# A change to a kernel

A Trainium2 kernel in raw Bass. Each change is traced through the code before it is run; then its result is given, and at the end why.

## The inputs

From the reference program:

~~~python
D_MODEL = 1024
BATCH = 1
SEQ = 256
DEPTH = 1
DEC_BATCH = 8
DEC_SEQ = 1
PAST_LEN = 2048
PAGE_SIZE = 128
D_CONV = D_MODEL
CONV_W = 3
D_SSM = D_MODEL
SSM_H = 16
SSM_GROUPS = D_SSM // SSM_H
STATE_N = 64
DT_MIN = 0.001
DT_MAX = 0.1
N_EXPERTS = 64
TOP_K = 8
N_ROUTE_GROUPS = 8
TOPK_GROUPS = 4
D_EXPERT = 256
D_SHARED = 256
ROUTED_SCALE = 2.5
LN_EPS = 1e-5
ALPHA = (2.0 * DEPTH) ** 0.25
BETA = (8.0 * DEPTH) ** -0.25
D_IN = 3 * D_CONV + D_SSM + 2 * D_MODEL
kernel_name = "hybrid_shortconv_s5_moe_decode_step"
F32 = jnp.float32
~~~

The reference program's inputs, by name, type and shape:

~~~text
x_prompt: float32 [1, 256, 1024]
x_sample: float32 [8, 1, 1024]
state_conv: float32 [1, 8, 2, 1024]
state_ssm_re: float32 [1, 8, 64, 64]
state_ssm_im: float32 [1, 8, 64, 64]
w_in: float32 [1, 1024, 6144]
b_in: float32 [1, 6144]
conv_w: float32 [1, 3, 1024]
w_conv_out: float32 [1, 1024, 1024]
a_re: float32 [1, 64, 64]
a_im: float32 [1, 64, 64]
log_dt: float32 [1, 64]
ssm_b_re: float32 [1, 64, 64, 16]
ssm_b_im: float32 [1, 64, 64, 16]
ssm_c_re: float32 [1, 64, 16, 64]
ssm_c_im: float32 [1, 64, 16, 64]
ssm_d: float32 [1, 1024]
w_glu: float32 [1, 1024, 1024]
b_glu: float32 [1, 1024]
w_ssm_out: float32 [1, 1024, 1024]
w_o: float32 [1, 1024, 1024]
ln1_g: float32 [1, 1024]
ln1_b: float32 [1, 1024]
w_router: float32 [1, 1024, 64]
router_bias: float32 [1, 64]
w_gate: float32 [1, 64, 1024, 256]
w_up: float32 [1, 64, 1024, 256]
w_down: float32 [1, 64, 256, 1024]
ws_gate: float32 [1, 1024, 256]
ws_up: float32 [1, 1024, 256]
ws_down: float32 [1, 256, 1024]
ln2_g: float32 [1, 1024]
ln2_b: float32 [1, 1024]
~~~

## The kernel

This version passes the check below. Parts that the changes do not touch are left out, as marked.

~~~python
from contextlib import ExitStack
import numpy as np
import concourse.bass as bass
from concourse import mybir
ALU = mybir.AluOpType
ACT = mybir.ActivationFunctionType
AX = mybir.AxisListType
F32 = mybir.dt.float32
I32 = mybir.dt.int32
BF16 = mybir.dt.bfloat16
P = 128
D = 1024
KC = D // P
LP = 256
NS = 8
T = LP + NS
G, H, N = 64, 16, 64
NT = G * N // P
# ... lines 19 to 23 left out
HC = KC // 2
E = 64
F = 256
FC = F // P
TOPK, RG, TOPG = 8, 8, 4
EG = E // RG
ROUTED_SCALE = 2.5
EPS = 1e-5
ALPHA = 2.0 ** 0.25
TC = 3
US, CG, XC, BG, GA, GB, CONV, GLU, SSM, OUT = (i * KC for i in range(10))
STRIPS = 10 * KC
RING = 4
UNIT = 2
UNITS = NT // UNIT
# ... lines 39 to 49 left out
V_AIM = V_ARE + NT
V_LDT = V_AIM + NT
V_RB = V_LDT + NT
NV = V_RB + E
# ... lines 54 to 60 left out
        self.eng, self.sem, self.n = eng, sem, 0
    def did(self, ins):
        ins.then_inc(self.sem, 1)
        self.n += 1
        return self.n
    def settle(self):
        self.eng.wait_ge(self.sem, self.n)
def build(nc, x_t, w_front, vecs, b_sm, c_sm, h0, conv_state, w_router, w_gu, w_dn,
          o_y, o_conv_p, o_conv_s, o_ssm_p, o_ssm_s):
    with ExitStack() as ctx:
        def sb(name, shape, dt=F32):
            return ctx.enter_context(nc.sbuf_tensor(name, shape, dt))
        def sem(name):
            return ctx.enter_context(nc.semaphore(name))
# ... lines 75 to 82 left out
            assert at <= flat.shape[1], (at, flat.shape)
            return out
        SL = 64
        SLOTS = 4
        PAIRS = E // 2
        BIG = float(1 << 20)
# ... lines 89 to 96 stand in the diff
        ones = sb("ones", [P, P])
        tri = sb("tri", [P, P])
        tri16 = sb("tri16", [P, P], BF16)
        ones16 = sb("ones16", [P, P], BF16)
        mu = sb("mu", [P, 3, T])
        sml = sb("sml", [P, 24, NT])
# ... lines 103 to 105 left out
        xT = sb("xT", [P, KC, T])
        us = sb("us", [P, KC, T])
        cgb = sb("cgb", [P, KC, T])
        xcb = sb("xcb", [P, KC, T])
        bgb = sb("bgb", [P, KC, T])
        ring = sb("ring", [P, RING, KC, P])
        low = sb("low", [P, 6 * D])
        high = sb("high", [P, 2 * NT * T + 4096 + 2 * NT * SEG + NT * ROW + 2 * NT * 32 + 2 * NT * NS])
        b_in_sm, bb, bT = carve(low[:], (2, NT, 32), (2, NT, 32), (2, KC, P))
        prod_odd, = carve(low[:], (2, 4, UNIT * LP))
        gab, gbb = carve(low[:], (KC, T), (KC, T))
        xt, prod, cosT, sinT, decay, cS, h0s = carve(
            high[:], (2, NSEG, NT, ROW), (2, 4, UNIT * LP), (NT, SEG), (NT, SEG), (NT, ROW), (2, NT, 32), (2, NT, NS))
        x_rows, xg, dn_6, y_flat = carve(low[:], (D,), (KC, P), (FC, D), (2 * D,))
        y_terms, = carve(y_flat.bitcast(BF16)[:, 0:3 * D], (3, D))
        _, hT = carve(sml[:].rearrange("p a t -> p (a t)"), (64,), (FC, T))
        sil, wts = carve(mu[:].rearrange("p a t -> p (a t)"), (FC, T), (TC, E))
        hT_sl, h_sl, sil_sl = carve(mu[:].rearrange("p a t -> p (a t)"), (FC, 2 * SL), (F,), (F,))
        gu_ring, dn_ring, y_rest, _, gu_4 = carve(high[:], (SLOTS, KC, 2 * F), (SLOTS, FC, D), (D,), (64,), (KC, 2 * F))
        wr = y_rest[:, 0:KC * E].rearrange("p (k e) -> p k e", k=KC)
        xrow = [y_flat[:, 0:D], y_flat[:, D:2 * D], y_rest]
        scores, rt = carve(xg.rearrange("p k s -> p (k s)"), (TC, E), (4, TC, E))
        top8, cmp, before, scores_t = carve(x_rows, (TC, RG, 8), (TC, RG, RG), (RG, RG), (2 * P,))
        gu_5, = carve(ring[:].rearrange("p s k m -> p (s k m)"), (KC, 2 * F))
        dn_4, = carve(bgb[:].rearrange("p k t -> p (k t)"), (FC, D))
        dn_5, = carve(us[:].rearrange("p k t -> p (k t)"), (FC, D))
        dn_7, = carve(xcb[:].rearrange("p k t -> p (k t)"), (FC, D))
# ... lines 133 to 136 left out
        val_flat, pos, s_flat, iota, pk_flat, small, group, token_no, sw_flat = carve(
            xT[:].rearrange("p k t -> p (k t)"), (TC * E * 3,), (TC, E), (2 * TC * SL,), (2, SL), (TC * E // 2,), (64,), (3, TC, RG), (T,), (T,))
        val, = carve(val_flat.bitcast(BF16), (TC, E, 2, 3))
        S, = carve(s_flat.bitcast(BF16), (2, TC, 2 * SL))
        sw, = carve(sw_flat.bitcast(BF16), (2, T))
        pk, = carve(pk_flat.bitcast(BF16), (TC, E))
        wr_g = y_flat[:, D:D + KC * E].rearrange("p (k e) -> p k e", k=KC)
        HT = T - P
        logits_t = y_flat[:, D + KC * E:D + KC * E + HT]
        sw_last, channel_sum, sw_sums = carve(xT[:].rearrange("p k t -> p (k t)"), (T,), (T,), (2, T))
# ... lines 147 to 152 stand in the diff
        router_bias = sml[:, 23, 0:1]
        psum = ctx.enter_context(nc.psum_tensor("banks", [P, 8, 512], F32))
        Y_BANK = (4, 5)
        X_BANKS = (psum[:, 0:2], psum[:, 2:4], psum[:, 4:6])
        scores_in = psum[:].rearrange("p b f -> p (b f)")[:, 6 * 512 - E:6 * 512 - E + TC * E].rearrange("p (c e) -> p c e", c=TC)
        s_vec, s_b, s_c, s_h0, s_cst = (sem(n) for n in ("vec_loaded", "b_loaded", "c_loaded", "h0_loaded", "cst_loaded"))
        slot_loaded = [sem(f"slot{i}_loaded") for i in range(RING)]
        x_in = [sem(f"x_part{i}_loaded") for i in range(X_PARTS)]
        second_strip = [sem(f"second_strip_half{h}_loaded") for h in range(2)]
        strips_done = sem("strips_done")
        bank_free = [sem(f"bank{i}_free") for i in range(2)]
# ... lines 164 to 170 left out
        scores_cleared = sem("scores_cleared")
# ... lines 172 to 189 left out
        v_ready = sem("v_ready")
        u_ready = sem("u_ready")
        glu_ready = sem("glu_ready")
        m_ready = sem("m_ready")
        conv_stored = sem("conv_stored")
        ssm_stored = sem("ssm_stored")
# ... lines 196 to 201 stand in the diff
        logits_ready = sem("logits_ready")
        scores_ready = sem("scores_ready")
        gained = sem("router_gained")
        bias_out = sem("router_bias_out")
        bias_ready = sem("router_bias_ready")
        logits_scaled = sem("logits_scaled")
# ... lines 208 to 211 left out
        xrow_turned = sem("xrow_turned")
        xrow_ready = sem("xrow_ready")
# ... lines 214 to 217 left out
        iotas_ready = sem("iotas_ready")
# ... lines 219 to 260 left out
        def over_segments(table, k):
            return table[:, UNIT * k:UNIT * k + UNIT].rearrange("p (o t) s -> p o t s", o=1).broadcast_to([P, NSEG, UNIT, SEG])
        def by_segments(ap):
            return ap.rearrange("p t (g s) -> p g t s", s=SEG)
        def half_prod(k, i):
            return (prod, prod_odd)[k // 2 % 2][:, k % 2, i].rearrange("p (g t s) -> p g t s", t=UNIT, s=SEG)
        def sine_product(c, u, r):
            return prod[:, c % 2, 2 * u + r].rearrange("p (g t s) -> p g t s", t=UNIT, s=SEG)
        def prompt_part(r, k):
# ... lines 270 to 275 stand in the diff
            MORE = (6, 5, 5, 6)
            MOST = TURNS + sum(MORE)
            assert 2 + PER_TURN * TURNS == PAIRS and len(MORE) == T // SL
            def n_turns(eng):
                eng.wait_ge(lists_ready, 1)
                return eng.value_load(rounds[0:1, 0:1], min_val=TURNS, max_val=MOST)
            HALVES = [slice(D // 2 * h, D // 2 * (h + 1)) for h in range(2)]
            @block.sync
            def _(sp):
                for i in range(X_PARTS):
                    part = slice(KC // X_PARTS * i, KC // X_PARTS * (i + 1))
                    sp.dma_start(xT[:, part], x_t[:, part]).then_inc(x_in[i], 16)
                    sp.dma_start(ring[:, 0, part], w_front[0, :, P * part.start:P * part.stop]).then_inc(x_in[i], 16)
                    if i == 0:
                        sp.dma_start(vec[:], vecs).then_inc(s_vec, 16)
                for h in range(2):
                    sp.dma_start(ring[:, 1, HC * h:HC * h + HC], w_front[1, :, P * HC * h:P * HC * (h + 1)]).then_inc(second_strip[h], 16)
                sp.dma_start(ring[:, 2], w_front[2]).then_inc(slot_loaded[2], 16)
                sp.dma_start(b_in_sm, b_sm).then_inc(s_b, 16)
                sp.dma_start(ring[:, 3], w_front[3]).then_inc(slot_loaded[3], 16)
                sp.dma_start(h0s, h0).then_inc(s_h0, 16)
                sp.dma_start(cst[:], conv_state).then_inc(s_cst, 16)
                sp.dma_start(cS, c_sm).then_inc(s_c, 16)
                def load_gu(s, w, halves=range(2)):
                    for h in halves:
                        sp.dma_start(gu[s][:, HC * h:HC * h + HC], w[:, HC * 2 * F * h:HC * 2 * F * (h + 1)]).then_inc(gu_in[s][h], 16)
# ... lines 302 to 307 stand in the diff
                        sp.dma_start(o_conv_p, cgb[:, :, LP - 2:LP]).then_inc(conv_stored, 16)
                        sp.dma_start(o_conv_s[:, :, 0], cst[:, :, 1]).then_inc(conv_stored, 16)
                        sp.dma_start(o_conv_s[:, :, 1], cgb[:, :, LP:T]).then_inc(conv_stored, 16)
                    if n == GLU + 2:
                        sp.wait_ge(fin_ready, 4)
                        sp.dma_start(o_ssm_p, sml[:, 18:20]).then_inc(ssm_stored, 16)
# ... lines 314 to 320 stand in the diff
                        if kind == "gu":
                            load_gu(s, w_gu[e])
# ... lines 323 to 328 stand in the diff
                sp.dma_start(dn[5], w_dn[1]).then_inc(dn_in[5], 16)
                sp.wait_ge(x1_scaled, KC)
                sp.dma_start(dn[7], w_dn[6]).then_inc(dn_in[7], 16)
                for c in range(TC):
                    sp.wait_ge(xrow_ready, c + 1)
                    sp.dma_start(x_dram[c * P:c * P + tok[c]], xrow[c][0:tok[c]]).then_inc(rows_stored, 16)
# ... lines 335 to 339 left out
                def refill(it, slots, downs, experts):
                    for h, through in enumerate((gu_mid, gu_done)):
                        sp.wait_ge(through, it + 1)
                        for s, e in zip(slots, experts):
                            sp.dma_start(gu[s][:, HC * h:HC * h + HC], w_gu[bass.ds(e, 1), :, HC * 2 * F * h:HC * 2 * F * (h + 1)].rearrange("o p f -> (o p) f")).then_inc(gu_in[s][h], 16)
# ... lines 345 to 352 left out
                with sp.Fori(0, refills) as q:
                    for k in range(5, 5 + PER_TURN):
                        refill(q * PER_TURN + k, SLOT_PAIRS[k % 3], DOWN_PAIRS[(k + 3) % 6], [(q * (2 * PER_TURN) + (2 * k + 6 + j)) % E for j in range(2)])
# ... lines 356 to 362 left out
            def _(pool):
                st = Steps(pool, pool_own)
                st.did(pool.memset(ones[:], 1.0))
                st.did(pool.memset(ones16[:], 1.0))
                st.settle()
                pool.affine_select(out=ident[:], in_=ones[:], pattern=[[-1, P]], compare_op=ALU.is_equal,
                                   fill=0.0, base=0, channel_multiplier=1).then_inc(ident_ready, 1)
                pool.affine_select(out=tri[:], in_=ones[:], pattern=[[1, P]], compare_op=ALU.is_gt,
# ... lines 371 to 375 left out
                    pool.tensor_tensor(prompt_part(0, k), half_prod(k, 0), half_prod(k, 1), ALU.add)
                    pool.tensor_tensor(prompt_part(1, k), half_prod(k, 2), half_prod(k, 3), ALU.subtract).then_inc(xt_made, 1)
                pool.wait_ge(scanned, 1)
                for r in range(2):
                    pool.tensor_copy(samples(h0s[:, r]), xt[:, r, :, :, SEG:ROW]).then_inc(fin_ready, 1)
                pool.wait_ge(router_loaded, 16)
# ... lines 382 to 396 stand in the diff
                last_x = pool.to_reg(T - 1)
                def gather(u):
                    pool.sem_inc(rows_moved, 1)
                    pool.indirect_dma_start(x_rows, None, x_dram, bass.IndirectOffsetOnAxis(ap=idx[:, u:u + 1], axis=0),
                                            bounds_check=last_x, oob_is_err=False).then_inc(gathered[u], 16)
                for u in range(2):
# ... lines 403 to 415 left out
            def _(act):
                act.wait_ge(before_ready, 1)
                act.activation(tri16[:], tri[:], ACT.Copy).then_inc(tri_ready, 1)
                act.wait_ge(angles_ready, 1)
                act.activation(sml[:, 8:10], sml[:, 8:10], ACT.Sin).then_inc(sines_ready, 1)
                act.wait_ge(s_vec, 16)
                def projected(n, out, func):
                    act.wait_ge(strips_done, n + 1)
                    act.activation(out[:, n % KC], psum[:, 6 + n % 2, 0:T], func,
                                   bias=vec[:, V_BIN + n:V_BIN + n + 1]).then_inc(bank_free[n % 2], 1)
# ... lines 426 to 434 left out
                for n in range(XC, BG):
                    projected(n, xcb, ACT.Identity)
                for n in range(BG, GA):
                    projected(n, bgb, ACT.Identity)
# ... lines 439 to 446 left out
                for n in range(CONV - 1, GLU):
                    if n >= CONV:
                        act.wait_ge(strips_done, n + 1)
                        act.activation(bgb[:, n % KC], psum[:, 6 + n % 2, 0:T], ACT.Copy).then_inc(bank_free[n % 2], 1)
                    for c in range(KC):
                        if GELU_AFTER[c] == n:
                            gelu(c)
                for n in range(GLU, SSM):
                    act.wait_ge(strips_done, n + 1)
# ... lines 456 to 461 stand in the diff
                    act.wait_ge(var_ready, nth + 1)
                    act.activation(mu[:, 1], mu[:, 0], ACT.Abs_reciprocal_sqrt).then_inc(std_ready, 1)
                squares(0, r_)
                act.activation(sml[0:1, 22, 0:1], ones[0:1, 0:1], ACT.Sigmoid)
                act.wait_ge(bias_out, 1)
                act.activation(router_bias, psum[:, 1, 0:1], ACT.Copy).then_inc(bias_ready, 1)
                act.wait_ge(scores_cleared, 1)
                act.wait_ge(bias_ready, 1)
                act.wait_ge(logits_scaled, 2)
                act.activation(scores_t[:, 0:HT], logits_t, ACT.Sigmoid, bias=router_bias).then_inc(scores_ready, 1)
# ... lines 472 to 474 left out
                for c in range(TC):
                    act.wait_ge(xrow_turned, c + 1)
                    act.activation(xrow[c][0:tok[c]], psum[0:tok[c], 2 * (c % 2):2 * (c % 2) + 2].rearrange("p b f -> p (b f)"), ACT.Copy).then_inc(xrow_ready, 1)
                act.wait_ge(picks_ready, 1)
                act.activation(x_rows.rearrange("p (k m) -> p k m", m=P), ones[:].rearrange("p (o m) -> p o m", o=1).broadcast_to([P, KC, P]),
# ... lines 480 to 490 left out
                for n in range(KC):
                    act.activation(acc[:, n], x1[:, n], ACT.Copy, scale=ALPHA).then_inc(acc_ready, 1)
                def visit(it, u, first=False, last=False):
                    act.wait_ge(gu_done, it + 1)
                    if first:
# ... lines 496 to 503 left out
                    if last:
                        act.wait_ge(gain_ready, it + 1)
                        for h, half in enumerate(HALVES):
                            act.wait_ge(last_dn, h + 1)
                            act.activation(y_rest[:, half], psum[:, 4 + h, :], ACT.Copy, scale=gain[:, u]).then_inc(last_rows, 1)
# ... lines 509 to 514 left out
                visit(0, 0, first=True)
# ... lines 516 to 524 left out
            def _(dve):
                st = Steps(dve, dve_own)
                def do(ins):
                    st.did(ins)
                    st.settle()
                V = vec
                a_re, a_im, ldt = (V[:, c:c + NT] for c in (V_ARE, V_AIM, V_LDT))
                S_ = [sml[:, i] for i in range(24)]
# ... lines 533 to 558 left out
                dve.sem_inc(angles_ready, 1)
# ... lines 560 to 576 left out
                def wide(v, m):
                    return v.rearrange("p (t o) -> p t o", o=1).broadcast_to([P, NT, m])
                scratch = prod.rearrange("p a i s -> p (a i s)")
                dve.wait_ge(s_b, 16)
                tmp = scratch[:, 0:NT * 32].rearrange("p (t c) -> p t c", c=32)
# ... lines 582 to 592 left out
                while m < SEG:
                    c0, s0 = cosT[:, :, 0:m], sinT[:, :, 0:m]
                    c1, s1 = cosT[:, :, m:2 * m], sinT[:, :, m:2 * m]
                    pa = scratch[:, 0:NT * m].rearrange("p (t s) -> p t s", s=m)
                    pb = scratch[:, NT * SEG:NT * SEG + NT * m].rearrange("p (t s) -> p t s", s=m)
# ... lines 598 to 614 left out
                q = [scratch[:, i * NT * NS:(i + 1) * NT * NS].rearrange("p (t b) -> p t b", b=NS) for i in range(4)]
# ... lines 616 to 624 left out
                def turned_back(c, r):
                    for j in range(2):
                        k = 2 * c + j
                        at = slice(UNIT * k, UNIT * k + UNIT)
# ... lines 629 to 663 left out
                dve.sem_inc(scanned, 1)
# ... lines 665 to 691 left out
                def convolution():
                    for b in range(2):
                        dve.wait_ge(bank_free[b], BG // 2)
                    dve.wait_ge(s_cst, 16)
                    do(dve.tensor_tensor(cgb[:], cgb[:], xcb[:], ALU.mult))
                    dve.sem_inc(u_ready, 1)
                    def cw(k, n):
                        return V[:, V_CW + k * KC + n:V_CW + k * KC + n + 1]
                    for n in range(KC):
                        st.did(dve.tensor_scalar(xcb[:, n], cgb[:, n], cw(2, n), None, ALU.mult))
                    st.settle()
                    for n in range(KC):
                        st.did(dve.scalar_tensor_tensor(xcb[:, n, 1:LP], cgb[:, n, 0:LP - 1], cw(1, n), xcb[:, n, 1:LP], ALU.mult, ALU.add))
                        st.did(dve.scalar_tensor_tensor(xcb[:, n, LP:T], cst[:, n, 1], cw(1, n), xcb[:, n, LP:T], ALU.mult, ALU.add))
                    st.settle()
                    for n in range(KC):
                        st.did(dve.scalar_tensor_tensor(xcb[:, n, 2:LP], cgb[:, n, 0:LP - 2], cw(0, n), xcb[:, n, 2:LP], ALU.mult, ALU.add))
                        st.did(dve.scalar_tensor_tensor(xcb[:, n, LP:T], cst[:, n, 0], cw(0, n), xcb[:, n, LP:T], ALU.mult, ALU.add))
                    st.settle()
                    for b in range(2):
                        dve.wait_ge(bank_free[b], GA // 2)
                    do(dve.tensor_tensor(xcb[:], xcb[:], bgb[:], ALU.mult))
                    dve.sem_inc(v_ready, 1)
                convolution()
                for c_ in range(KC):
                    if c_ > 1:
                        skip_added(c_ - 2)
                    for k in range(PB // UNIT * c_, PB // UNIT * (c_ + 1)):
                        turned_forward(k)
                for c_ in (KC - 2, KC - 1):
                    skip_added(c_)
# ... lines 723 to 744 stand in the diff
                def deviation(nth):
                    dve.wait_ge(centered, KC * (nth + 1))
                    dve.wait_ge(stat_out, 2 * nth + 2)
                    do(dve.tensor_scalar(mu[:, 0], psum[:, SQUARE_BANK[nth], 0:T], 1.0 / D, EPS, ALU.mult, ALU.add))
                    dve.sem_inc(var_ready, 1)
                    dve.wait_ge(std_ready, nth + 1)
                    do(dve.scalar_tensor_tensor(mu[:, 2], mu[:, 1], -0.5, mu[:, 0], ALU.mult, ALU.mult))
                    do(dve.tensor_tensor(mu[:, 2], mu[:, 2], mu[:, 1], ALU.mult))
                    do(dve.scalar_tensor_tensor(mu[:, 0], mu[:, 2], 1.5, mu[:, 1], ALU.add, ALU.mult))
# ... lines 754 to 770 stand in the diff
                    rows = slice(E * half, E * half + E)
                    dve.tensor_tensor(logits_t[rows], psum[rows, 0, 0:HT], mu[rows, 0, tokens], ALU.mult).then_inc(logits_scaled, 1)
                for n in range(KC):
                    dve.scalar_tensor_tensor(x1[:, n], r_[:, n], vec[:, V_LN + n:V_LN + n + 1], mu[:, 0], ALU.mult, ALU.mult).then_inc(x1_scaled, 1)
                dve.wait_ge(scores_turned, 1)
                rb = vec[:, V_RB:V_RB + E].rearrange("p (o e) -> p o e", o=1).broadcast_to([P, TC, E])
                st.did(dve.tensor_copy(scores, scores_in))
                do(dve.tensor_tensor(biased, scores_in, rb, ALU.add))
                for c in range(TC):
# ... lines 780 to 784 left out
                me = gs.rearrange("p c (g o) -> p c g o", o=1).broadcast_to([P, TC, RG, RG])
                other = gs.rearrange("p c (o g) -> p c o g", o=1).broadcast_to([P, TC, RG, RG])
                earlier = before.rearrange("p (o g) h -> p o g h", o=1).broadcast_to([P, TC, RG, RG])
                do(dve.tensor_tensor(cmp, other, me, ALU.is_equal))
                do(dve.tensor_tensor(cmp, cmp, earlier, ALU.mult))
                do(dve.tensor_reduce(cnt, cmp, AX.X, ALU.add))
                do(dve.tensor_tensor(cmp, other, me, ALU.is_gt))
                do(dve.tensor_reduce(rank, cmp, AX.X, ALU.add))
                do(dve.tensor_tensor(rank, rank, cnt, ALU.add))
                do(dve.tensor_scalar(rank, rank, float(TOPG), GONE, ALU.is_ge, ALU.mult))
                gm = rank.rearrange("p c (g o) -> p c g o", o=1).broadcast_to([P, TC, RG, EG])
                do(dve.tensor_tensor(masked.rearrange("p c (g e) -> p c g e", g=RG), biased.rearrange("p c (g e) -> p c g e", g=RG), gm, ALU.add))
                for c in range(TC):
                    st.did(dve.max(top8[:, c, 0], masked[:, c]))
                st.settle()
                for c in range(TC):
# ... lines 801 to 806 stand in the diff
                dve.sem_inc(picks_ready, 1)
                st.did(dve.tensor_scalar(left, pk, -1000.0, 1000.0, ALU.mult, ALU.add))
# ... lines 809 to 815 stand in the diff
                                      iota[:, u].rearrange("p (c j s) -> p c j s", c=1, j=1).broadcast_to([P, TC, 2, SL]),
                                      p2.rearrange("p c (j s) -> p c j s", s=1).broadcast_to([P, TC, 2, SL]), ALU.is_equal).then_inc(select_ready, 1)
                    dve.wait_ge(select_ready, nth)
                    dve.tensor_scalar(p2, p2, -float(SL), None, ALU.add).then_inc(shifted, 1)
                def number(u, base):
                    dve.wait_ge(dve_idx, base + 2)
                    dve.tensor_scalar(dest[:, u], meta[:, u, 1:2], 0.0, BIG, ALU.is_equal, ALU.mult).then_inc(dve_idx, 1)
                    dve.wait_ge(dve_idx, base + 3)
                    dve.scalar_tensor_tensor(idx[:, u:u + 1], meta[:, u, 1:2], -1.0, dest[:, u], ALU.add, ALU.add).then_inc(idx_ready, 1)
                def indices(u, base):
                    for j in range(2):
# ... lines 827 to 840 stand in the diff
                do(dve.tensor_reduce(cm, over, AX.X, ALU.add))
                st.did(dve.tensor_scalar(rounds[:, 0:1], cm, 1.0, float(TURNS), ALU.mult, ALU.add))
                do(dve.tensor_scalar(rounds[:, 1:2], cm, 1.0, float(TURNS - 1), ALU.mult, ALU.add))
                dve.sem_inc(lists_ready, 1)
                do(dve.tensor_reduce(total, wts, AX.X, ALU.add))
                do(dve.reciprocal(total, total))
                do(dve.tensor_scalar(total, total, ROUTED_SCALE, None, ALU.mult))
                do(dve.tensor_tensor(wts, wts, total.rearrange("p (c o) -> p c o", o=1).broadcast_to([P, TC, E]), ALU.mult))
                for term in range(2):
                    do(dve.tensor_copy(val[:, :, :, 0, term], wts))
                    do(dve.tensor_tensor(wts, wts, val[:, :, :, 0, term], ALU.subtract))
                do(dve.tensor_copy(val[:, :, :, 0, 2], wts))
                dve.sem_inc(weights_ready, 1)
                for u in range(2):
                    dve.wait_ge(weights_out, u + 1)
                    for j in range(2):
                        h = slice(SL * j, SL * j + SL)
                        dve.tensor_reduce(meta[h, u, 0:1], psum[h, 6, 3 * j:3 * j + 3], AX.X, ALU.add).then_inc(weights_read, 1)
# ... lines 859 to 865 left out
                def add(n, first, bank):
                    dve.wait_ge(combined, first + (n + 1))
# ... lines 868 to 900 left out
                dve.sem_inc(added, 1)
# ... lines 902 to 910 left out
                dve.tensor_reduce(channel_sum, acc.rearrange("p k t -> p t k"), AX.X, ALU.add).then_inc(channels_summed, 1)
                for h, half in enumerate(HALVES):
                    dve.wait_ge(last_rows, h + 1)
                    do(dve.tensor_reduce(row_sum[:, h], y_rest[:, half], AX.X, ALU.add))
# ... lines 915 to 919 left out
                        dve.wait_ge(added, last + n)
                        center(1, acc, n - 2)
                deviation(1)
                for n in range(KC):
                    dve.scalar_tensor_tensor(x1[:, n], acc[:, n], vec[:, V_LN + 2 * KC + n:V_LN + 2 * KC + n + 1], mu[:, 0], ALU.mult, ALU.mult).then_inc(y_scaled, 1)
            @block.tensor
# ... lines 926 to 932 stand in the diff
                            pe.wait_ge(rhs_ready, k + 1)
                        if n == 0 and k % (KC // X_PARTS) == 0:
                            pe.wait_ge(x_in[k // (KC // X_PARTS)], 16 * 2)
                        if n == 1 and k % HC == 0:
                            pe.wait_ge(second_strip[k // HC], 16)
                        ins = pe.matmul(psum[:, 6 + n % 2, 0:T], ring[:, n % RING, k], rhs[:, k], start=(k == 0), stop=(k == KC - 1))
                        if k == KC - 1:
                            ins.then_inc(strips_done, 1)
                        if between is not None:
                            between(k)
                def state_inputs(c, r):
                    nth = 4 * c + 2 * r
                    if r == 0:
                        pe.wait_ge(bank_free[c % 2], c // 2 + 1)
                    if nth > 1:
                        pe.wait_ge(bx_used, nth - 1)
                    for i in range(PB):
                        rows = slice(32 * i, 32 * i + 32)
# ... lines 951 to 967 left out
                for n in range(US, CG):
# ... lines 969 to 975 left out
                    strip(n, xT)
                for n in range(CG, GLU):
                    def inputs_between(k, n=n):
                        if k % HC == HC - 1:
                            state_inputs(n - X_FROM, k // HC)
# ... lines 981 to 986 left out
                    strip(n, xT if n < CONV else xcb, between=inputs_between if X_FROM <= n < X_FROM + KC else None)
                    if n in Y_AFTER:
                        outputs(Y_AFTER.index(n))
                for n in range(GLU, SSM):
                    strip(n, us, rhs_ready=z_ready if n == GLU else None)
                for n in range(SSM, OUT):
# ... lines 993 to 1022 stand in the diff
                        rows = slice(E * half, E * half + E)
                        ins = pe.transpose(scores_in[:, c], scores_t[rows, at:at + P], ident[rows, rows])
                    ins.then_inc(scores_turned, 1)
                def shared_in(f, first, end):
                    for k in range(first, end):
                        ins = pe.matmul(psum[:, SHARED_BANKS[f], 0:T], gu[3][:, k, f * P:f * P + P], x1[:, k], start=(k == 0), stop=(k == KC - 1))
                    if end == KC:
# ... lines 1030 to 1042 left out
                            ins.then_inc(xrow_turned, 1)
                    shared_in(0, k, k + 1)
                shared_in(1, 0, HC)
                pe.wait_ge(xrow_ready, 1)
                for k in range(KC):
                    ins = turn_x1(2, k)
                ins.then_inc(xrow_turned, 1)
                pe.wait_ge(tri_ready, 1)
# ... lines 1051 to 1057 stand in the diff
                        ins = pe.matmul(psum[:, 6, 0:6], S[:, u, c], val[:, c, u * 2:u * 2 + 2, q], start=(c == 0), stop=(c == TC - 1))
                    ins.then_inc(out, 1)
                def select(u, pair):
                    for c in range(TC):
                        ins = pe.matmul(psum[:, 6, 0:12], S[:, u, c], val[:, c, bass.ds(pair * 2, 2)].rearrange("p e q v -> p (e q v)"), start=(c == 0), stop=(c == TC - 1))
                    ins.then_inc(selected, 1)
# ... lines 1064 to 1067 left out
                shared_in(2, 0, HC)
                pe.wait_ge(select_ready, 1)
                select_part(0, 1, selected)
                pe.wait_ge(xrow_ready, TC)
                shared_in(3, 0, HC).then_inc(shared_mid, 1)
# ... lines 1073 to 1075 left out
                shared_in(1, HC, KC)
                shared_in(2, HC, KC)
# ... lines 1078 to 1082 left out
                shared_in(3, HC, KC)
# ... lines 1084 to 1094 left out
                def combine(u, first, shared):
                    for n in range(KC):
                        if n >= SUMS:
                            pe.wait_ge(added, first + (n - SUMS + 2))
# ... lines 1099 to 1102 left out
                def visit(it, u, slots, downs, loaded, first_down=None, before=None, gathers=None, shared=None):
                    pe.wait_ge(xg_ready, it + 1)
                    for k in range(KC):
                        for j in range(2):
                            if k % HC == 0:
                                pe.wait_ge(gu_in[slots[j]][k // HC], loaded + (16 if slots[j] == 3 else 0))
                            ins = pe.matmul(psum[SL * j:SL * j + SL, GU_BANK, :], xg[:, k, SL * j:SL * j + SL], gu[slots[j]][:, k],
                                            start=(k == 0), stop=(k == KC - 1))
                        if k == HC - 1:
# ... lines 1112 to 1158 left out
                def combine_last(n):
                    pe.wait_ge(last_rows, 1 + n // HC)
                    pe.matmul(psum[:, LAST_BANKS[n], 0:T], y_rest[:, n * P:n * P + P], sw_last, start=True, stop=True).then_inc(combined, 1)
                def mean_of(src, start=False, stop=False):
                    return pe.matmul(psum[:, MEAN_BANK[1], 0:T], ones[:], src, start=start, stop=stop)
# ... lines 1164 to 1169 left out
                for n in range(HC):
                    combine_last(n)
                pe.wait_ge(rows_summed, 2)
                mean_of(sw_sums[:, 1], stop=True).then_inc(stat_out, 1)
                for n in range(HC, KC):
# ... lines 1175 to 1177 left out
                sum_squares(1)
def kernel(x_prompt, x_sample, state_conv, state_ssm_re, state_ssm_im,
# ... lines 1180 to 1191 left out
    def by_state(v):
        v = a(v).reshape(v.shape[:-2] + (NT, P))
# ... lines 1194 to 1199 left out
    bin_ = chunks(a(b_in)[0].reshape(6, D)[order])
# ... lines 1201 to 1205 left out
    b_sm = np.zeros((P, 2, NT, 32), f32)
    c_sm = np.zeros((P, 2, NT, 32), f32)
    for r, (b, c) in enumerate(((ssm_b_re, ssm_c_re), (ssm_b_im, ssm_c_im))):
        b = a(b)[0].reshape(NT, 2, N, H)
        c = a(c)[0].reshape(NT, 2, H, N)
# ... lines 1211 to 1218 left out
    def experts_out(w, n):
        return a(w).reshape(n, FC, P, D).transpose(0, 2, 1, 3).reshape(n, P, FC * D)
    arrays = {
# ... lines 1222 to 1228 left out
        "w_router": a(w_router)[0].reshape(KC, P, E).transpose(1, 0, 2),
        "w_gu": np.concatenate([experts_in(w_gate[0], w_up[0], E), experts_in(ws_gate[0], ws_up[0], 1)], axis=0),
        "w_dn": np.concatenate([experts_out(w_down[0], E), experts_out(ws_down[0], 1)], axis=0),
    }
    outs = {"o_y": (P, KC, T), "o_conv_p": (P, KC, 2), "o_conv_s": (P, KC, 2, NS), "o_ssm_p": (P, 2, NT), "o_ssm_s": (P, 2, NT, NS)}
# ... lines 1234 to 1242 left out
    y = res["o_y"].transpose(2, 1, 0).reshape(T, D)
    conv_p = res["o_conv_p"].transpose(2, 1, 0).reshape(1, 1, 2, D)
    conv_s = res["o_conv_s"].transpose(3, 2, 1, 0).reshape(1, NS, 2, D)
# ... lines 1246 to 1248 left out
    return (c(y[:LP].reshape(1, LP, D)), c(y[LP:].reshape(NS, 1, D)), c(conv_p), c(ssm_p[0]), c(ssm_p[1]),
            c(conv_s), c(ssm_s[0]), c(ssm_s[1]))
~~~

## The check

Each version is built for the chip and then run in the instruction-level simulator with its race detector on. The run must end, and the outputs must be finite and agree with the reference within bounds. A version can fail by a data race, a semaphore race, a deadlock, NaN or inf, wrong values, a read of memory that it has not written, or a refusal by the build. The simulator fills memory that was never written with NaN and refuses most reads of bytes that still belong to an earlier tile. The race detector takes semaphore waits and drains, with what follows from them, as order. Queue order serves between TensorE's matmuls and transposes, except in the row-tile case below; on another engine it does not order a compute instruction's write after an earlier compute instruction's read, whatever the distance. It also counts as data races, when nothing orders them, two engines on one PSUM bank and 32-partition quadrant, reads included; two matmuls from different row tiles of one tiling mode into one bank and quadrant; and two Pool instructions in which different Q7 cores both read or both write the same 16 partitions, the cores being counted from each operand's start partition. A wait on an engine's compute instruction covers its earlier compute instructions. Most reads of SBUF or PSUM bytes last written under another tensor's name are refused, padding included.

## Change 1, to the kernel above

~~~diff
--- before.py
+++ after.py
@@ -89,8 +89,9 @@
         GU_BANK = 0
         SUM_BANKS = (1, 7, 4, 5)
         SUMS = len(SUM_BANKS)
-        MEAN_BANK, SQUARE_BANK = (4, 2), (7, 6)
+        MEAN_BANK, SQUARE_BANK = (4, 2), (5, 6)
         SHARED_BANKS = (7, 4, 5, 1)
+        TOTAL_BANK = 0
         LAST_BANKS = (3, 6, 1, 7, 0, 5, 4, 3)
         vec = sb("vec", [P, NV])
         ident = sb("ident", [P, P])
@@ -147,6 +148,8 @@
         meta, dest, gain, row_sum = carve(sml[:].rearrange("p a t -> p (a t)"), (2, 2), (2, 1), (2, 1), (2, 1))
         r_, x1, sq = xcb[:], cgb[:], us[:]
         acc = x1
+        POOL_SQUARES = 6
+        strip_sums, weight_sum = (sml[:].rearrange("p a t -> p (a t)")[:, a:b] for a, b in ((0, KC * KC), (2 * NT, 2 * NT + KC)))
         tok = [P, P, NS]
         x_dram = nc.dram_tensor("x_rows_dram", [T, D], F32, kind="Internal").ap()
         tokid = small[:, 0:TC]
@@ -196,6 +199,10 @@
         centered = sem("centered")
         squared = sem("squared")
         stat_out = sem("stat_out")
+        weights_summed = sem("out_weights_summed")
+        mean_parts = sem("first_mean_parts_ready")
+        squares_summed = sem("first_squares_summed")
+        constants_ready = sem("router_constants_ready")
         var_ready = sem("var_ready")
         std_ready = sem("std_ready")
         x1_ready = sem("x1_ready")
@@ -270,6 +277,8 @@
             return xt[:, r, :, UNIT * k:UNIT * k + UNIT, 0:SEG]
         def samples(ap):
             return ap.rearrange("p t (g i) -> p g t i", i=SS)
+        def strip_count(n):
+            return 16 * (n // RING + (0 if n % RING < 2 else 1))
         with nc.Block() as block:
             PER_TURN = 6
             TURNS = (PAIRS - 2) // PER_TURN
@@ -302,6 +311,8 @@
                 parts = [("gu", 2, 0), ("dn", 2, 0), ("gu", 3, 1), ("dn", 3, 1), ("gu", 0, 4), ("dn", 4, 2), ("gu", 4, 2), ("dn", 5, 3), ("gu", E, 3), ("dn", E, 6)]
                 for n in range(RING, STRIPS):
                     sp.wait_ge(strips_done, n - RING + 1)
+                    if n - RING >= OUT:
+                        sp.wait_ge(weights_summed, n - RING - OUT + 1)
                     sp.dma_start(ring[:, n % RING], w_front[n]).then_inc(slot_loaded[n % RING], 16)
                     if n == CONV + RING:
                         sp.wait_ge(u_ready, 1)
@@ -314,7 +325,7 @@
                         sp.dma_start(o_ssm_s, h0s).then_inc(ssm_stored, 16)
                         sp.wait_ge(y_ready_ssm, KC)
                         sp.dma_start(wr, w_router).then_inc(router_loaded, 16)
-                    if n > GLU + 2 and n % 2 == 0 and parts:
+                    if n > GLU + 2 and (n % 2 == 0 and n < STRIPS - 2 or n == STRIPS - 1):
                         kind, e, s = parts.pop(0)
                         if s == 4:
                             sp.wait_ge(ssm_stored, 16 * 2)
@@ -323,6 +334,7 @@
                         else:
                             sp.dma_start(dn[s], w_dn[e]).then_inc(dn_in[s], 16)
                 sp.wait_ge(strips_done, STRIPS)
+                sp.wait_ge(weights_summed, KC)
                 load_gu(5, w_gu[1])
                 sp.dma_start(dn[4], w_dn[0]).then_inc(dn_in[4], 16)
                 sp.wait_ge(stat_out, 2)
@@ -382,15 +394,28 @@
                 pool.wait_ge(y_ready_ssm, KC)
                 for k in range(KC):
                     pool.tensor_scalar(wr_g[:, k], wr[:, k], vec[:, V_LN + k:V_LN + k + 1], None, ALU.mult).then_inc(gained, 1)
-                pool.wait_ge(strips_done, STRIPS)
+                pool.wait_ge(glu_ready, 1)
+                pool.memset(scores_t, 0.5).then_inc(scores_cleared, 1)
                 pool.affine_select(out=before, in_=ones[:, 0:RG * RG].rearrange("p (g h) -> p g h", g=RG), pattern=[[1, RG], [-1, RG]],
                                    compare_op=ALU.is_gt, fill=0.0, base=0, channel_multiplier=0).then_inc(before_ready, 1)
+                for k in range(1, POOL_SQUARES):
+                    pool.wait_ge(squared, k + 1)
+                    if k > 1:
+                        pool.wait_ge(squares_summed, k - 1)
+                    pool.tensor_tensor(sq[:, 0], sq[:, 0], sq[:, k], ALU.add).then_inc(squares_summed, 1)
+                pool.wait_ge(strips_done, STRIPS)
                 for b in range(2):
                     pool.wait_ge(bank_free[b], STRIPS // 2)
                 for u in range(2):
                     pool.iota(iota[:, u].rearrange("p (a c b) -> p a c b", a=2, c=8), pattern=[[32, 2], [1 - 2 * u, 8], [8, 4]], base=7 * u,
                               channel_multiplier=0, allow_small_or_imprecise_dtypes=True).then_inc(iotas_ready, 1)
                 pool.iota(tokid, pattern=[[P, TC]], base=1, channel_multiplier=1, allow_small_or_imprecise_dtypes=True).then_inc(iotas_ready, 1)
+                pool.memset(pk, 0.0).then_inc(constants_ready, 1)
+                pool.memset(val[:, :, :, 1, 2], 0.0).then_inc(constants_ready, 1)
+                for c in range(TC):
+                    pool.memset(val[:, c, :, 1, 1], float(P * c)).then_inc(constants_ready, 1)
+                pool.wait_ge(iotas_ready, 3)
+                pool.tensor_copy(val[:, :, :, 1, 0], tokid[:, 0:1].rearrange("p (c o) -> p c o", o=1).broadcast_to([P, TC, E])).then_inc(constants_ready, 1)
                 pool.iota(token_no, pattern=[[1, T]], base=1, channel_multiplier=0, allow_small_or_imprecise_dtypes=True).then_inc(numbers_ready, 1)
                 pool.wait_ge(rows_stored, 16 * TC)
                 pool.wait_ge(gathers_cleared, 1)
@@ -456,6 +481,7 @@
                     act.activation(xcb[:, n % KC], psum[:, 6 + n % 2, 0:T], ACT.Sigmoid,
                                    bias=vec[:, V_BGLU + n % KC:V_BGLU + n % KC + 1]).then_inc(bank_free[n % 2], 1)
                 def squares(nth, src):
+                    act.activation(sml[0:1, 22, 0:1], ones[0:1, 0:1], ACT.Abs_reciprocal_sqrt)
                     for n in range(KC):
                         act.wait_ge(centered, nth * KC + n + 1)
                         act.activation(sq[:, n], src[:, n], ACT.Square).then_inc(squared, 1)
@@ -723,22 +749,44 @@
                 for b in range(2):
                     dve.wait_ge(bank_free[b], GLU // 2)
                 do(dve.tensor_tensor(bgb[:], bgb[:], gab, ALU.mult))
+                do(dve.tensor_reduce(mu[:, 2], xT[:].rearrange("p k t -> p t k"), AX.X, ALU.add))
+                do(dve.tensor_scalar(mu[:, 2], mu[:, 2], ALPHA, None, ALU.mult))
                 dve.wait_ge(z_ready, KC)
                 dve.wait_ge(conv_stored, 16 * 3)
                 for n in range(GLU, SSM):
                     dve.wait_ge(bank_free[n % 2], n // 2 + 1)
                     dve.tensor_tensor(cgb[:, n % KC], us[:, n % KC], xcb[:, n % KC], ALU.mult).then_inc(glu_ready, 1)
+                def sum_weights(n):
+                    dve.wait_ge(slot_loaded[n % RING], strip_count(n))
+                    dve.tensor_reduce(strip_sums.rearrange("p (n k) -> p n k", n=KC)[:, n - OUT], ring[:, n % RING], AX.X, ALU.add).then_inc(weights_summed, 1)
+                def sum_inputs(first, end):
+                    for k in range(first, end):
+                        do(dve.scalar_tensor_tensor(mu[:, 2], bgb[:, k], weight_sum[:, k:k + 1], mu[:, 2], ALU.mult, ALU.add))
+                def residual(n):
+                    dve.wait_ge(strips_done, n + 1)
+                    dve.scalar_tensor_tensor(xcb[:, n % KC], xT[:, n % KC], ALPHA, psum[:, 6 + n % 2, 0:T], ALU.mult, ALU.add).then_inc(bank_free[n % 2], 1)
                 for n in range(SSM, OUT):
                     c_ = n % KC
                     dve.wait_ge(strips_done, n + 1)
                     dve.tensor_tensor(gbb[:, c_], psum[:, 6 + n % 2, 0:T], gbb[:, c_], ALU.mult).then_inc(bank_free[n % 2], 1)
                     dve.wait_ge(bank_free[n % 2], n // 2 + 1)
                     dve.tensor_tensor(bgb[:, c_], gbb[:, c_], bgb[:, c_], ALU.add).then_inc(m_ready, 1)
-                for n in range(OUT, STRIPS):
-                    dve.wait_ge(strips_done, n + 1)
-                    dve.scalar_tensor_tensor(xcb[:, n % KC], xT[:, n % KC], ALPHA, psum[:, 6 + n % 2, 0:T], ALU.mult, ALU.add).then_inc(bank_free[n % 2], 1)
+                    if n + 3 >= OUT:
+                        sum_weights(n + 3)
+                dve.wait_ge(m_ready, KC)
+                for n in range(OUT, STRIPS - 1):
+                    residual(n)
+                    if n + 3 < STRIPS:
+                        sum_weights(n + 3)
+                    if n + 3 == STRIPS - 1:
+                        dve.wait_ge(weights_summed, KC)
+                        do(dve.tensor_reduce(weight_sum, strip_sums.rearrange("p (n k) -> p k n", n=KC), AX.X, ALU.add))
+                        sum_inputs(0, 3)
+                    if n + 2 == STRIPS - 1:
+                        sum_inputs(3, KC)
+                        dve.sem_inc(mean_parts, 1)
                 for b in range(2):
-                    dve.wait_ge(bank_free[b], STRIPS // 2)
+                    dve.wait_ge(bank_free[b], STRIPS // 2 - b)
                 def center(nth, src, n):
                     dve.wait_ge(stat_out, 2 * nth + 1)
                     dve.scalar_tensor_tensor(src[:, n], psum[:, MEAN_BANK[nth], 0:T], -1.0 / D, src[:, n], ALU.mult, ALU.add).then_inc(centered, 1)
@@ -754,17 +802,14 @@
                 biased, masked, left, picked = (rt[:, i] for i in range(4))
                 gs, rank, cnt = (group[:, i] for i in range(3))
                 total, cm, over = small[:, 30:33], small[:, 33:34], small[:, 34:38]
-                def constants():
-                    dve.memset(scores_t, 0.5).then_inc(scores_cleared, 1)
-                    dve.wait_ge(iotas_ready, 3)
-                    st.did(dve.memset(pk, 0.0))
-                    st.did(dve.tensor_copy(val[:, :, :, 1, 0], tokid[:, 0:1].rearrange("p (c o) -> p c o", o=1).broadcast_to([P, TC, E])))
-                    st.did(dve.memset(val[:, :, :, 1, 2], 0.0))
-                    for c in range(TC):
-                        st.did(dve.memset(val[:, c, :, 1, 1], float(P * c)))
-                for n in range(KC):
+                dve.wait_ge(stat_out, 1)
+                do(dve.scalar_tensor_tensor(mu[:, 1], xT[:, KC - 1], -ALPHA * D, psum[:, MEAN_BANK[0], 0:T], ALU.mult, ALU.add))
+                for n in range(KC - 1):
                     center(0, r_, n)
-                constants()
+                dve.wait_ge(strips_done, STRIPS)
+                dve.scalar_tensor_tensor(r_[:, KC - 1], mu[:, 1], -1.0 / D, psum[:, 6 + (STRIPS - 1) % 2, 0:T], ALU.mult, ALU.add).then_inc(centered, 1)
+                dve.wait_ge(centered, KC)
+                dve.sem_inc(bank_free[(STRIPS - 1) % 2], 1)
                 deviation(0)
                 dve.wait_ge(logits_ready, 1)
                 for half, tokens in enumerate((slice(0, HT), slice(P, T))):
@@ -801,6 +846,7 @@
                     st.did(dve.match_replace(left[:, c], top8[:, c, 0], masked[:, c], 3 * GONE))
                 st.settle()
                 do(dve.tensor_tensor(picked, left, masked, ALU.not_equal))
+                dve.wait_ge(constants_ready, 3 + TC)
                 st.did(dve.tensor_copy(pk[:, 0:2], picked[:, 0:2]))
                 st.did(dve.tensor_copy(pk[0:NS, 2], picked[0:NS, 2]))
                 st.settle()
@@ -809,7 +855,6 @@
                 do(dve.tensor_tensor(wts, scores, picked, ALU.mult))
                 dve.wait_ge(counted, 1)
                 do(dve.tensor_tensor(pos, psum[:, 6, 0:TC * E].rearrange("p (c e) -> p c e", c=TC), left, ALU.add))
-                do(dve.tensor_reduce(cm, psum[:, 6, TC * E:TC * E + E], AX.X, ALU.max))
                 def select(u, pair, nth):
                     p2 = pos[:, :, bass.ds(pair * 2, 2)]
                     dve.tensor_tensor(S[:, u].rearrange("p c (j s) -> p c j s", j=2),
@@ -827,14 +872,15 @@
                         h = slice(SL * j, SL * j + SL)
                         dve.tensor_reduce(meta[h, u], psum[h, 6, 6 * j:6 * j + 6].rearrange("p (q v) -> p q v", q=2), AX.X, ALU.add).then_inc(dve_idx, 1)
                     number(u, base)
+                dve.wait_ge(iotas_ready, 3)
                 for u in range(2):
                     select(u, u, u + 1)
-                for u in range(2):
                     dve.wait_ge(selected, u + 1)
                     for j in range(2):
                         h = slice(SL * j, SL * j + SL)
                         dve.tensor_reduce(meta[h, u, 1:2], psum[h, 6, 3 * j:3 * j + 3], AX.X, ALU.add).then_inc(dve_idx, 1)
                     number(u, 3 * u)
+                do(dve.tensor_reduce(cm, psum[:, TOTAL_BANK, 0:E], AX.X, ALU.max))
                 for i, more in enumerate(MORE):
                     st.did(dve.tensor_scalar(over[:, i:i + 1], cm, float(SL * (i + 1)), float(more), ALU.is_gt, ALU.mult))
                 st.settle()
@@ -926,7 +972,7 @@
             def _(pe):
                 def strip(n, rhs, rhs_ready=None, between=None):
                     if n >= 2:
-                        pe.wait_ge(slot_loaded[n % RING], 16 * (n // RING + (0 if n % RING < 2 else 1)))
+                        pe.wait_ge(slot_loaded[n % RING], strip_count(n))
                         pe.wait_ge(bank_free[n % 2], n // 2)
                     for k in range(KC):
                         if rhs_ready is not None:
@@ -993,30 +1039,36 @@
                     strip(n, cgb, rhs_ready=glu_ready if n == SSM else None)
                 def column_sum(k, src, bank):
                     return pe.matmul(psum[:, bank, 0:T], ones[:], src[:, k], start=(k == 0), stop=(k == KC - 1))
-                def sum_residual(k):
-                    pe.wait_ge(bank_free[(OUT + k) % 2], (OUT + k) // 2 + 1)
-                    return column_sum(k, r_, MEAN_BANK[0])
+                def mean_between(k):
+                    if k == 3:
+                        pe.wait_ge(mean_parts, 1)
+                        pe.matmul(psum[:, MEAN_BANK[0], 0:T], ones[:], mu[:, 2], start=True, stop=True).then_inc(stat_out, 1)
                 for n in range(OUT, STRIPS):
-                    strip(n, bgb, rhs_ready=m_ready if n == OUT else None)
-                    if n > OUT:
-                        sum_residual(n - 1 - OUT)
-                sum_residual(KC - 1).then_inc(stat_out, 1)
+                    strip(n, bgb, rhs_ready=m_ready if n == OUT else None, between=mean_between if n == STRIPS - 1 else None)
                 def sum_squares(nth):
                     for k in range(KC):
                         pe.wait_ge(squared, nth * KC + k + 1)
                         ins = column_sum(k, sq, SQUARE_BANK[nth])
                     ins.then_inc(stat_out, 1)
+                def logits(first, end):
+                    for k in range(first, end):
+                        pe.wait_ge(centered, k + 1)
+                        for half, tokens in enumerate((slice(0, HT), slice(P, T))):
+                            ins = pe.matmul(psum[E * half:E * half + E, 0, 0:HT], wr_g[:, k], r_[:, k, tokens], start=(k == 0), stop=(k == KC - 1))
+                    return ins
+                pe.wait_ge(gained, KC)
+                logits(0, HC)
+                for k in range(POOL_SQUARES, KC):
+                    pe.wait_ge(squared, k + 1)
+                    pe.matmul(psum[:, SQUARE_BANK[0], 0:T], ones[:], sq[:, k], start=(k == POOL_SQUARES), stop=False)
+                pe.wait_ge(squares_summed, POOL_SQUARES - 1)
+                pe.matmul(psum[:, SQUARE_BANK[0], 0:T], ones[:], sq[:, 0], start=False, stop=True).then_inc(stat_out, 1)
+                logits(HC, KC).then_inc(logits_ready, 1)
                 pe.wait_ge(router_loaded, 16)
                 for k in range(KC):
                     for half in range(2):
                         ins = pe.matmul(psum[E * half:E * half + E, 1, 0:1], wr[:, k], vec[:, V_LN + KC + k:V_LN + KC + k + 1], start=(k == 0), stop=(k == KC - 1))
                 ins.then_inc(bias_out, 1)
-                sum_squares(0)
-                pe.wait_ge(gained, KC)
-                for k in range(KC):
-                    for half, tokens in enumerate((slice(0, HT), slice(P, T))):
-                        ins = pe.matmul(psum[E * half:E * half + E, 0, 0:HT], wr_g[:, k], r_[:, k, tokens], start=(k == 0), stop=(k == KC - 1))
-                ins.then_inc(logits_ready, 1)
                 def turn_scores():
                     pe.wait_ge(scores_ready, 1)
                     for c, (half, at) in enumerate(((0, 0), (1, 0), (1, P))):
@@ -1051,7 +1103,7 @@
                 pe.wait_ge(picks_ready, 1)
                 for c in range(TC + 1):
                     for b in range(min(c + 1, TC)):
-                        ins = pe.matmul(psum[:, 6, c * E:c * E + E], tri16[:] if b == c else ones16[:], pk[:, b], start=(b == 0), stop=(b == min(c, TC - 1)))
+                        ins = pe.matmul(psum[:, 6, c * E:c * E + E] if c < TC else psum[:, TOTAL_BANK, 0:E], tri16[:] if b == c else ones16[:], pk[:, b], start=(b == 0), stop=(b == min(c, TC - 1)))
                 ins.then_inc(counted, 1)
                 def select_part(u, q, out):
                     for c in range(TC):
~~~

### Trace

1. Hunks in order.
 - SQUARE_BANK[0] goes from 7 to 5, and TOTAL_BANK = 0 is new.
 - `strip_sums` (sml columns 0..63) and `weight_sum` (64..71) are new views.
 - Four semaphores and `strip_count` are added.
 - SP waits on `weights_summed`, and the last part moves to n = 79.
 - Pool takes over the `scores_t` memset, the partial square sums into sq[:,0], and the pk/val constants.
 - ACT gains a dummy Abs_reciprocal_sqrt.
 - DVE forms the mean from column sums of the output weights, and centers strip 79 straight from PSUM.
 - The `cm` read moves to bank 0 and to a later place.
 - PE sends one mean matmul inside strip 79, interleaves logits with squares, and writes the count total to bank 0.

2. SP parts. The strip bases are GLU = 56, SSM = 64, OUT = 72 and STRIPS = 80. The old rule pops at 60, 62, ..., 78, ten times. The new rule pops at 60, ..., 76 (nine) and at 79 (one). The list has ten entries, so `parts.pop(0)` never meets an empty list.

3. Ring reuse. `sum_weights` runs for 72, 73, 74 at n = 69, 70, 71, and for 75..79 at n = 72..76. Load 76 waits for `weights_summed` 1 and load 79 for 4. For strip 72, `strip_count` gives 16*18 = 288; for 74 it gives 16*19 = 304. The next load into a slot cannot start before DVE has summed it, so no later increment can meet the wait early. `gu[5]`, which lies in the ring, waits for `weights_summed` KC.

4. Does strip 79 deadlock on `mean_parts`? PE strip 79 needs bank_free[1] >= 39, which is residual(77). DVE then runs `sum_inputs(3, KC)` and raises `mean_parts`, with no need of strip 79. Load 79 needs strips_done 76 and weights_summed 4; both come from before n = 76's `sum_weights(79)`. There is no cycle.

5. Arithmetic. mu[:,2] is ALPHA times the sum of x plus bgb times the weight sums; the ones matmul adds the partitions. For the last strip, mu[:,1] = -ALPHA*D*x + total, and times -1/D that is ALPHA*x - mean; adding PSUM bank 7 gives the centered residual. `dve.wait_ge(bank_free[b], STRIPS // 2 - b)` is 40 and 39, and the sem_inc after `centered` KC brings the second to 40, which Pool requires. `dn[4]` over bgb waits for strips_done 80, and PE reached that only after `mean_parts`, so the bgb reads are finished.

6. Squares. Pool adds k = 1..5 with waits on `squared` k+1 and on its own previous step. PE opens bank 5 at k = 6, adds k = 7, then sq[:,0] after `squares_summed` 5. The total covers all eight. stat_out is 1 at the mean and 2 here, as `deviation(0)` expects. Bank 5 also carries the first columns of `scores_in`, but those transposes follow `scores_ready`, which follows `deviation(0)`.

7. Is the removed early `iotas_ready` wait missed by the DVE read of `before`? DVE waits for stat_out 2, which follows `squares_summed` 5, a Pool instruction after the affine_select. A wait on an engine's compute instruction covers its earlier compute instructions, so `before` is covered. The memset of `scores_t` lies in gab's bytes (low 448..703); the last printed gab read is settled before the first `glu_ready`.

8. Constants. The increments are 1 + 1 + 3 + 1 = 6, and DVE waits for 3 + TC = 6 before writing pk. The Pool copy reads tokid after `iotas_ready` 3. 128 and 256 are exact in BF16. The xT bytes are free once bank_free[1] is 40. All of these operands are SBUF, so Pool may touch them.

9. The ACT dummy writes sml[0,22,0], and the Sigmoid dummy writes it again. Between them ACT waits on `var_ready`, which follows stat_out 2 and so `squared`, incremented by ACT instructions after the first dummy. The two writes are ordered.

10. TOTAL_BANK. For c = 3 PE now writes `psum[:, TOTAL_BANK, 0:E]`, bank 0, columns 0..63, all 128 partitions. Who else uses bank 0 then? ACT evacuates the turned rows with `psum[0:tok[c], 2 * (c % 2):2 * (c % 2) + 2]`. For c = 0 that is banks 0 and 1, for c = 1 banks 2 and 3, and for c = 2 banks 0 and 1 again, partitions 0..7. PE's `pe.wait_ge(xrow_ready, 1)` before `turn_x1(2, k)` agrees with that reuse.

11. Is the ACT read for c = 2 ordered before the total's matmul? PE runs `turn_x1(2, k)`, increments `xrow_turned`, then waits only for `tri_ready` and `picks_ready` before the count matmuls. `tri_ready` is ACT's first activation and says nothing of the row copies. `picks_ready` comes from DVE, whose printed waits on the way are scores_turned and constants_ready. The latter is raised by Pool before its `rows_stored` wait. None of them follows `xrow_ready` 3. PE's own `pe.wait_ge(xrow_ready, TC)` stands after the count matmuls and after `select_part(0, 1, selected)`.

12. Could a left-out line supply the order? The lines between `turn_x1(2, ...)` and the count matmuls are printed. DVE lines 780 to 784 are left out, within or next to the score loop; nothing printed there suggests a wait on ACT's row copies. Before the change the total went to bank 6, so no such order was needed. ACT's third copy may thus still be pending or running when PE overwrites columns 0..63 of bank 0, the very bytes it reads. By the Trainium skill's PSUM page, a TensorE write and a ScalarE read in one bank and quadrant collide and are not arbitrated.

13. The later `cm` read from bank 0 has a similar question against GU_BANK = 0. The weights work waits for DVE's `weights_ready`, which follows `cm`, but PE's wait for it is in left-out lines. It also shares bank 0 with that ACT read, though DVE passes `selected` first, which does not cover `xrow_ready` 3 either.

14. Weighing. Loads, mean, squares and constants are ordered. The first fault met is the PE write of the total into bank 0 against ACT's evacuation of the third row block. Even when timing happens to separate the two, no semaphore orders them. The forecast is a data race on PSUM bank 0.

Verdict before the run: it fails with a data race (chance of passing: 8 in 100).

### Result

The version failed with a data race.

~~~text
PsumBankConflict: PSUM bank conflict (core 0): PE WRITE(banks) and the earlier Activation READ(banks) both use PSUM bank 0, partitions 0-31, and nothing orders them: the earlier instruction is Activation instruction #100 and engine PE is only synchronized with Activation instructions through #98.
Prior Instruction I-975 : ACT Activation wait:S[xrow_turned]>=3 out=[dt.float32@high_set+24576:[[29760, 8], [1, 1024]]] in=[dt.float32@banks_set:[[4096, 8], [1, 1024]], 0, 1, 0] func=ActivationFunctionType.Copy  update:S[xrow_ready]++1
Current Instruction I-3866 :  PE Matmult out=[dt.float32@banks_set:[[4096, 128], [1, 64]]] in=[dt.bfloat16@xT_set+2560:[[4224, 128], [1, 64]], dt.bfloat16@ones16_set:[[128, 128], [1, 128]]] start_tensor_calc=True stop_tensor_calc=False tile_size=(128, 128) tile_position=(0, 0) 
~~~

## Trying a fix

Step 11 found it: I-3866 is the total's first matmul in bank 0, and I-975 (Activation #100) is the third row copy. PE is synchronized only through #98, the copy behind `xrow_ready` 1. The total must follow `xrow_ready` TC; the wait is placed before that matmul alone.

~~~diff
--- before.py
+++ after.py
@@ -1103,4 +1103,6 @@
                 pe.wait_ge(picks_ready, 1)
                 for c in range(TC + 1):
+                    if c == TC:
+                        pe.wait_ge(xrow_ready, TC)
                     for b in range(min(c + 1, TC)):
                         ins = pe.matmul(psum[:, 6, c * E:c * E + E] if c < TC else psum[:, TOTAL_BANK, 0:E], tri16[:] if b == c else ones16[:], pk[:, b], start=(b == 0), stop=(b == min(c, TC - 1)))
~~~

The third ACT copy needs only `xrow_turned` 3, already raised by PE, so the wait adds no cycle. Through `counted` it also orders DVE's `cm` read after that copy. The remaining risk is a later PE write to bank 0 through `GU_BANK`, since `idx_ready` now precedes the `cm` read; a left-out PE wait for `weights_ready` likely covers it. A pass is likelier than not. Chance of passing: 77 in 100.

The patched version passed the check.

The run confirms that the wait orders the total after the third row copy without a deadlock, and the check found no further fault behind this one; the patched version was not run on a chip. The patch cures the fault and keeps bank 0. It gives up the overlap of that copy with the total, `counted`, `shared_in(2, 0, HC)` and `select_part(0, 1, selected)`. The forecast's reliance on a PE wait for `weights_ready` guessed at left-out lines; the pass does not show which wait orders the `cm` read.

## Why change 1 failed

The rule is the check's and the Trainium skill's PSUM page: two engines in one bank and quadrant need ordering. Before the change the total went to bank 6, which the row copies never read, so no order with the third copy was needed. A chip would be harmed if they overlap: the page gives `PSUM_COLLISION` and wrong reads. A write landing first also destroys columns 0 to 63 of those rows.

The trace in hindsight. Step 11 decided it, with step 10's bank arithmetic. Step 13 errs in "which does not cover `xrow_ready` 3 either": DVE reaches that `cm` read after `selected` 2, and the one printed increment before `pe.wait_ge(xrow_ready, TC)` is the first, so the second, on left-out lines, likely follows that wait. In the patched version `counted` covers the third copy in any case. Step 13's `GU_BANK` doubt rests on left-out lines; the patched version keeps the total in bank 0 and the late `cm` read, and the check found no race there. Step 12 guessed about left-out DVE lines, and the message settles that they gave no order.

To carry over. When a matmul output moves to another PSUM bank, list the other engines' accesses to that bank in the 32-partition quadrants that the matmul writes, every loop trip of a rotating bank expression included. Check that each of them is ordered before or after the matmul. Where a semaphore count orders the earlier ones, it must cover the last trip that touches the bank.
